# Moving the four output-projection weight chunks of cross attention out of the ring into free arena regions, with earlier prefetch of those chunks and of the first expert unit

A Trainium2 kernel in raw Bass, reviewed for correctness before it was run.

## The reference

~~~python
import jax, jax.numpy as jnp
from jax import lax
import numpy as np
D_MODEL = 1024
BATCH = 1
SEQ = 256
DEPTH = 1
CHUNK = 64
Q_BLOCK = 128
RWKV_WIDTH = D_MODEL // 2
RWKV_HEAD = 64
RWKV_HEADS = RWKV_WIDTH // RWKV_HEAD
DECAY_LORA = 64
AAA_LORA = 64
GATE_LORA = 128
DIFF_WIDTH = D_MODEL - RWKV_WIDTH
DIFF_HEAD = 64
DIFF_HEADS = DIFF_WIDTH // (2 * DIFF_HEAD)
MEM_LEN = 256
XATTN_HEADS = 4
XATTN_HEAD = D_MODEL // XATTN_HEADS
N_EXPERTS = 32
TOP_K = 4
D_FF = D_MODEL
SWIGLU_LIMIT = 7.0
SWIGLU_ALPHA = 1.702
MOE_BLOCK = 256
NORM_EPS = 1e-5
GN_EPS = 64e-5
RWKV_COL_SIZES = (RWKV_WIDTH, RWKV_WIDTH, RWKV_WIDTH, DECAY_LORA, AAA_LORA, GATE_LORA)
SHIFT_COLS = sum(RWKV_COL_SIZES)
IN_COLS = SHIFT_COLS + 3 * DIFF_WIDTH
kernel_name = "hybrid_rwkv7_diffattn_moe_block"
def rms_norm(x, g):
    xf = x.astype(jnp.float32)
    y = xf * lax.rsqrt(jnp.mean(xf * xf, axis=-1, keepdims=True) + NORM_EPS)
    return (y * g.astype(jnp.float32)).astype(x.dtype)
def token_shift(p):
    return jnp.pad(p, ((0, 0), (1, 0), (0, 0)))[:, :-1]
def split_cols(p, sizes):
    idx = np.cumsum(sizes)[:-1].tolist()
    return jnp.split(p, idx, axis=-1)
def rwkv7_group(p, mu, w0, w2, a0, a2, g2, k_k, k_a, r_k, lnx_g, lnx_b):
    B, T, _ = p.shape
    H, N = RWKV_HEADS, RWKV_HEAD
    p = p + (token_shift(p) - p) * mu
    r, k, v, wd, ad, gd = split_cols(p, RWKV_COL_SIZES)
    w = -jax.nn.softplus(-(w0 + jnp.tanh(wd) @ w2)) - 0.5
    decay = jnp.exp(-jnp.exp(w.astype(jnp.float32)))
    a = jax.nn.sigmoid(a0 + ad @ a2)
    g = jax.nn.sigmoid(gd) @ g2
    kk = (k * k_k).reshape(B, T, H, N).astype(jnp.float32)
    kk = kk / jnp.maximum(jnp.sqrt(jnp.sum(kk * kk, axis=-1, keepdims=True)), 1e-12)
    k = k * (1.0 + (a - 1.0) * k_a)
    hs = lambda t: jnp.moveaxis(t.reshape(B, T, H, N).astype(jnp.float32), 1, 0)
    rh, kh, vh, ah = hs(r), hs(k), hs(v), hs(a)
    xs = (rh, hs(decay), kh, vh, jnp.moveaxis(kk, 1, 0), ah)
    def step(S, inp):
        rt, wt, kt, vt, kkt, at = inp
        sa = jnp.einsum('bhvk,bhk->bhv', S, -kkt)
        S = S * wt[:, :, None, :] + sa[..., None] * (kkt * at)[:, :, None, :] + vt[..., None] * kt[:, :, None, :]
        return S, jnp.einsum('bhvk,bhk->bhv', S, rt)
    S0 = jnp.zeros((B, H, N, N), jnp.float32)
    _, y = lax.scan(step, S0, xs)
    mean = jnp.mean(y, axis=-1, keepdims=True)
    var = jnp.mean(jnp.square(y - mean), axis=-1, keepdims=True)
    yn = ((y - mean) * lax.rsqrt(var + GN_EPS)).reshape(T, B, H * N)
    yn = yn * lnx_g.astype(jnp.float32) + lnx_b.astype(jnp.float32)
    yn = jnp.moveaxis(yn, 0, 1).reshape(B, T, H, N)
    bonus = jnp.sum(jnp.moveaxis(rh * kh, 0, 1) * r_k.astype(jnp.float32), axis=-1, keepdims=True) * jnp.moveaxis(vh, 0, 1)
    out = (yn + bonus).reshape(B, T, H * N).astype(p.dtype) * g
    return out
def diff_attn_group(q, k, v, lam_q1, lam_k1, lam_q2, lam_k2, subln_g, lambda_init):
    B, T, _ = q.shape
    H, d = DIFF_HEADS, DIFF_HEAD
    NB = T // Q_BLOCK
    qh = jnp.transpose(q.reshape(B, T, H, 2, d), (0, 2, 3, 1, 4))
    kh = jnp.transpose(k.reshape(B, T, H, 2, d), (0, 2, 3, 1, 4))
    vh = jnp.transpose(v.reshape(B, T, H, 2 * d), (0, 2, 1, 3))
    lam = (jnp.exp(jnp.sum(lam_q1.astype(jnp.float32) * lam_k1.astype(jnp.float32)))
           - jnp.exp(jnp.sum(lam_q2.astype(jnp.float32) * lam_k2.astype(jnp.float32))) + lambda_init)
    scale = d ** -0.5
    qb = jnp.moveaxis(qh.reshape(B, H, 2, NB, Q_BLOCK, d), 3, 0)
    k_chunk = jnp.arange(T) // CHUNK
    def block(args):
        qi, bi = args
        s = jnp.einsum('bhcqd,bhckd->bhcqk', qi, kh).astype(jnp.float32) * scale
        q_chunk = (bi * Q_BLOCK + jnp.arange(Q_BLOCK)) // CHUNK
        allowed = k_chunk[None, :] <= q_chunk[:, None]
        s = jnp.where(allowed, s, -1e30)
        pr = jax.nn.softmax(s, axis=-1)
        attn = pr[:, :, 0] - lam * pr[:, :, 1]
        return jnp.einsum('bhqk,bhkd->bhqd', attn.astype(vh.dtype), vh)
    o = lax.map(block, (qb, jnp.arange(NB)))
    o = jnp.moveaxis(o, 0, 2).reshape(B, H, T, 2 * d)
    o = rms_norm(o, subln_g) * (1.0 - lambda_init)
    return jnp.transpose(o, (0, 2, 1, 3)).reshape(B, T, H * 2 * d)
def cross_attn(hn, memn, wq, wkv, wo):
    B, T, _ = hn.shape
    q = (hn @ wq).reshape(B, T, XATTN_HEADS, XATTN_HEAD)
    kv = memn @ wkv
    km, vm = jnp.split(kv, 2, axis=-1)
    km = km.reshape(B, MEM_LEN, XATTN_HEADS, XATTN_HEAD)
    vm = vm.reshape(B, MEM_LEN, XATTN_HEADS, XATTN_HEAD)
    s = jnp.einsum('bqhd,bkhd->bhqk', q, km).astype(jnp.float32) * (XATTN_HEAD ** -0.5)
    pr = jax.nn.softmax(s, axis=-1).astype(vm.dtype)
    o = jnp.einsum('bhqk,bkhd->bqhd', pr, vm).reshape(B, T, D_MODEL)
    return o @ wo
def moe(xn, router_w, router_b, w1, b1, w2, b2):
    B, T, D = xn.shape
    N = B * T
    xf = xn.reshape(N, D)
    logits = (xf @ router_w + router_b).astype(jnp.float32)
    top_v, top_i = lax.top_k(logits, TOP_K)
    gates = jax.nn.softmax(top_v, axis=-1).astype(xn.dtype)
    M = N * TOP_K
    flat_e = top_i.reshape(M).astype(jnp.int32)
    flat_tok = jnp.repeat(jnp.arange(N, dtype=jnp.int32), TOP_K)
    flat_g = gates.reshape(M)
    order = jnp.argsort(flat_e, stable=True)
    sorted_e = flat_e[order]
    counts = jnp.bincount(flat_e, length=N_EXPERTS).astype(jnp.int32)
    offsets = jnp.cumsum(counts) - counts
    padded_counts = ((counts + MOE_BLOCK - 1) // MOE_BLOCK) * MOE_BLOCK
    padded_end = jnp.cumsum(padded_counts)
    padded_off = padded_end - padded_counts
    dest = padded_off[sorted_e] + (jnp.arange(M, dtype=jnp.int32) - offsets[sorted_e])
    P = M + N_EXPERTS * MOE_BLOCK
    NBLK = P // MOE_BLOCK
    row_tok = jnp.full((P,), N, jnp.int32).at[dest].set(flat_tok[order])
    row_g = jnp.zeros((P,), xn.dtype).at[dest].set(flat_g[order])
    block_start = jnp.arange(NBLK, dtype=jnp.int32) * MOE_BLOCK
    block_e = jnp.minimum(jnp.sum(block_start[:, None] >= padded_end[None, :], axis=1), N_EXPERTS - 1)
    x_pad = jnp.concatenate([xf, jnp.zeros((1, D), xf.dtype)], axis=0)
    xin = x_pad[row_tok].reshape(NBLK, MOE_BLOCK, D)
    def expert_block(args):
        xb, e = args
        h = xb @ w1[e] + b1[e]
        gate, lin = jnp.split(h, 2, axis=-1)
        gate = jnp.minimum(gate, SWIGLU_LIMIT)
        lin = jnp.clip(lin, -SWIGLU_LIMIT, SWIGLU_LIMIT)
        act = gate * jax.nn.sigmoid(SWIGLU_ALPHA * gate) * (lin + 1.0)
        return act @ w2[e] + b2[e]
    yb = lax.map(expert_block, (xin, block_e)).reshape(P, D) * row_g[:, None]
    y = jax.ops.segment_sum(yb, row_tok, num_segments=N + 1)[:N]
    return y.reshape(B, T, D)
def setup_inputs(seed: int = 0) -> dict:
    key = jax.random.key(seed)
    ks = iter(jax.random.split(key, 40))
    L, D, E, F = DEPTH, D_MODEL, N_EXPERTS, D_FF
    nrm = lambda shape, s: jax.random.normal(next(ks), shape, jnp.float32) * s
    ratio = jnp.linspace(0.0, 1.0, RWKV_WIDTH, dtype=jnp.float32)
    return {
        "x": nrm((BATCH, SEQ, D), 1.0),
        "mem": nrm((BATCH, MEM_LEN, D), 1.0),
        "norm1_g": 1.0 + nrm((L, D), 0.02),
        "w_in": nrm((L, D, IN_COLS), D ** -0.5),
        "mu_shift": jax.random.uniform(next(ks), (L, SHIFT_COLS), jnp.float32),
        "w0": (-6.5 + 5.0 * ratio ** 0.9)[None, :] + nrm((L, RWKV_WIDTH), 0.1),
        "w2": nrm((L, DECAY_LORA, RWKV_WIDTH), 0.1 * DECAY_LORA ** -0.5),
        "a0": nrm((L, RWKV_WIDTH), 0.1),
        "a2": nrm((L, AAA_LORA, RWKV_WIDTH), AAA_LORA ** -0.5),
        "g2": nrm((L, GATE_LORA, RWKV_WIDTH), GATE_LORA ** -0.5),
        "k_k": 0.85 + nrm((L, RWKV_WIDTH), 0.02),
        "k_a": 1.0 + nrm((L, RWKV_WIDTH), 0.02),
        "r_k": nrm((L, RWKV_HEADS, RWKV_HEAD), 0.1),
        "lnx_g": 1.0 + nrm((L, RWKV_WIDTH), 0.02),
        "lnx_b": nrm((L, RWKV_WIDTH), 0.02),
        "lam_q1": nrm((L, DIFF_HEAD), 0.1),
        "lam_k1": nrm((L, DIFF_HEAD), 0.1),
        "lam_q2": nrm((L, DIFF_HEAD), 0.1),
        "lam_k2": nrm((L, DIFF_HEAD), 0.1),
        "subln_g": 1.0 + nrm((L, 2 * DIFF_HEAD), 0.02),
        "w_out": nrm((L, D, D), D ** -0.5),
        "norm2_g": 1.0 + nrm((L, D), 0.02),
        "mem_norm_g": 1.0 + nrm((L, D), 0.02),
        "wq_x": nrm((L, D, D), D ** -0.5),
        "wkv_x": nrm((L, D, 2 * D), D ** -0.5),
        "wo_x": nrm((L, D, D), D ** -0.5),
        "norm3_g": 1.0 + nrm((L, D), 0.02),
        "router_w": nrm((L, D, E), D ** -0.5),
        "router_b": nrm((L, E), 0.01),
        "moe_w1": nrm((L, E, D, 2 * F), D ** -0.5),
        "moe_b1": nrm((L, E, 2 * F), 0.01),
        "moe_w2": nrm((L, E, F, D), F ** -0.5),
        "moe_b2": nrm((L, E, D), 0.01),
        "final_g": 1.0 + nrm((D,), 0.02),
    }
def reference(x, mem, norm1_g, w_in, mu_shift, w0, w2, a0, a2, g2, k_k, k_a, r_k, lnx_g, lnx_b,
              lam_q1, lam_k1, lam_q2, lam_k2, subln_g, w_out, norm2_g, mem_norm_g, wq_x, wkv_x, wo_x,
              norm3_g, router_w, router_b, moe_w1, moe_b1, moe_w2, moe_b2, final_g):
    h = x
    for i in range(DEPTH):
        lambda_init = 0.8 - 0.6 * float(np.exp(-0.3 * i))
        xn = rms_norm(h, norm1_g[i])
        proj = xn @ w_in[i]
        p_rwkv = proj[..., :SHIFT_COLS]
        q_d, k_d, v_d = split_cols(proj[..., SHIFT_COLS:], (DIFF_WIDTH, DIFF_WIDTH, DIFF_WIDTH))
        y_rwkv = rwkv7_group(p_rwkv, mu_shift[i], w0[i], w2[i], a0[i], a2[i], g2[i],
                             k_k[i], k_a[i], r_k[i], lnx_g[i], lnx_b[i])
        y_diff = diff_attn_group(q_d, k_d, v_d, lam_q1[i], lam_k1[i], lam_q2[i], lam_k2[i],
                                 subln_g[i], lambda_init)
        h = h + jnp.concatenate([y_rwkv, y_diff], axis=-1) @ w_out[i]
        h = h + cross_attn(rms_norm(h, norm2_g[i]), rms_norm(mem, mem_norm_g[i]), wq_x[i], wkv_x[i], wo_x[i])
        h = h + moe(rms_norm(h, norm3_g[i]), router_w[i], router_b[i], moe_w1[i], moe_b1[i], moe_w2[i], moe_b2[i])
    return rms_norm(h, final_g)
_drawn_inputs = setup_inputs
def setup_inputs(seed=0):
    import zlib
    import numpy as np
    out = dict(_drawn_inputs(seed))
    spreads = {}
    factors = {'w2': 4.234,
     'k_k': 4.781,
     'k_a': 2.906,
     'lnx_g': 2.67,
     'norm2_g': 5.141,
     'mem_norm_g': 4.244,
     'moe_b1': 38.543,
     'moe_b2': 44.625,
     'final_g': 8.089,
     'norm3_g': 3.971,
     'router_b': 8.0}
    for name, (base, spread) in spreads.items():
        noise = np.random.default_rng([zlib.crc32(name.encode()), seed]).standard_normal(out[name].shape)
        drawn = base * np.exp(spread * noise) if base else spread * noise
        out[name] = __import__('jax').numpy.asarray(drawn.astype(out[name].dtype))
    for name, factor in factors.items():
        out[name] = (out[name] * factor).astype(out[name].dtype)
    return out
~~~

## The kernel before

This version passed the check below.

Parts that the change does not touch are left out, as marked.

~~~python
import itertools
from contextlib import ExitStack
import concourse.bass as bass
from concourse import mybir
F32 = mybir.dt.float32
I32 = mybir.dt.int32
U32 = mybir.dt.uint32
ALU = mybir.AluOpType
ACT = mybir.ActivationFunctionType
AX = mybir.AxisListType
P = 128
T = 256
NT = T // P
D = 1024
KC = D // P
RW = 512
NH = 8
NP = NH // 2
HD = 64
SHIFT = 3 * RW + 64 + 64 + 128
DH = 4
XH = 4
E = 32
CH = 32
NCH = T // CH
SUB = 16
F = 1024
TOPK = 4
EPS = 1e-5
GN_EPS = 64e-5
LAMBDA_INIT = 0.8 - 0.6
XSCALE = (D // XH) ** -0.5
DSCALE = 64 ** -0.5
NEG_EXP_HALF = -0.6065306597126334
SLOT = 2048
RING = 12
PRE = 3
UNIT = 4 * SLOT
SLOTS = 5
PER = 3
UNITS_ALL = PER * E
TURN = 5
SPLIT = (5, 7)
WCOL = 256
BLK = 64
PASSES = T // BLK
ROWS = [("norm1_g", KC), ("mu_shift", SHIFT // P), ("w0", 4), ("a0", 4), ("k_k", 4), ("k_a", 4), ("r_k", 4),
        ("lnx_g", 4), ("lnx_b", 4), ("norm2_g", KC), ("mem_norm_g", KC), ("norm3_g", KC), ("subln_g", 1)]
ROW = {}
NROWS = 0
# ... lines 51 to 53 left out
PRE_CHUNKS = {}
for _w, _m, _ns in (("in", "w_in", (2, 3, 6, 0, 1, 4, 5, 7, 8, 9, 10, 11, 12)), ("kv", "wkv_x", (0, 1, 2, 3, 4, 5)),
                    ("out", "w_out", range(4)), ("kv", "wkv_x", (6,)), ("wq", "wq_x", range(4)), ("kv", "wkv_x", (7,)),
                    ("wo", "wo_x", range(4))):
    for _n in _ns:
        PRE_CHUNKS[f"{_w}{_n}"] = (_m, _n)
ORDER = list(PRE_CHUNKS)
def program(nc, a, out):
    with ExitStack() as ctx:
        def sb(name, shape, dt=F32):
            return ctx.enter_context(nc.sbuf_tensor(name, shape, dt))
        sems = {}
        def sem(name):
            if name not in sems:
                sems[name] = ctx.enter_context(nc.semaphore(name))
            return sems[name]
        ring = sb("ring", [P, RING, SLOT])
        NF = 25088
        arena = sb("arena", [P, NF])
        ps = ctx.enter_context(nc.psum_tensor("ps", [P, 8, 512], F32))
        def cut(at, *shape):
# ... lines 75 to 83 left out
            if len(shape) == 4:
                v = v.rearrange("p (a b c d) -> p a b c d", a=shape[0], b=shape[1], c=shape[2])
            return v
        def side(slot, *shape):
            v = ring[:, slot:RING, :].rearrange("p a b -> p (a b)")
            n = 1
            for s in shape:
# ... lines 91 to 96 left out
            if len(shape) == 4:
                v = v.rearrange("p (a b c d) -> p a b c d", a=shape[0], b=shape[1], c=shape[2])
            return v
        H0, XT0, E0, P0, AR0, BT0, KT0, BK0, GT0, QD0 = 0, 2048, 4096, 11264, 14848, 16896, 17920, 18944, 20992, 22016
        h = cut(H0, NT, D)
        xT = cut(XT0, KC, T)
        lw, cs, aa, kk, t1, t2 = (cut(E0 + 1024 * n, NP, T) for n in range(6))
        t3 = cut(QD0 + 2048, NP, T)
        pT = cut(P0, SHIFT // P, T)
        rT, kT, vT = (pT[:, 4 * n:4 * n + 4, :] for n in range(3))
        AR = cut(AR0, NP, NT, 2, P)
        BT, KT = cut(BT0, NP, T), cut(KT0, NP, T)
# ... lines 109 to 116 left out
        LGMH = side(4, NT, NH, 4 * P)
# ... lines 118 to 121 left out
        PhiPsi = side(8, NCH, NP, 2 * HD)
        kmT = side(10, KC, T)
        memT = side(3, KC, T)
        memN = side(4, NT, D)
        vm = side(11, NT, D)
        soft = [cut(XT0 + 1024, 2, 512)] * 2 + [side(11, 2, 2, 512)[:, 1]]
        St = cut(BK0, NCH, NP, HD)
        RhT = cut(BT0, NP, T)
        Y0 = cut(KT0, NT, RW)
        Yn = cut(P0 + 1024, NT, RW)
        lamv = cut(GT0 + 256, 4, HD)
        lora = cut(QD0 + 2048, RW)
        g2s = cut(QD0 + 2560, RW)
        atT = [cut(P0 + 2048 + 512 * n, 512) for n in range(2)]
        L16, X16, w16 = (cut(E0 + 5120 + 256 * n, SUB, SUB) for n in range(3))
        rk = cut(E0 + 6144, NP, T)
        krs, kra, krb = (cut(KT0 + 256 * n, T) for n in range(3))
        odn = cut(XT0, NT, RW)
        dsq = cut(P0 + 3072, 512)
        osq = side(11, P)
        squares, squares2 = cut(P0, D), cut(P0 + D, D)
        sd = cut(P0 + 3072, NP, HD)
        bv = rT
        qx = cut(E0, KC, T)
        x2T = cut(E0 + 2048, KC, T)
        oT = cut(E0 + 2048, KC, T)
        px = [cut(P0 + 1024 * n, 2, 2, T) for n in range(XH // 2)]
        pxT = [cut(AR0 + 1024 * n, NT, 2, T) for n in range(XH // 2)]
        x3T = cut(E0, KC, T)
        R0 = E0 + 6144
        lg = cut(R0, NT, E)
# ... lines 153 to 155 left out
        b1a = cut(R0 + 448, 512)
        M0 = P0
        xe, xeT, gg, sg, ll, yy = (cut(M0 + 512 * n, 512) for n in range(6))
        ac, acT = sg, gg
        sel = cut(M0 + 3072, NT, BLK)
        selg = cut(M0 + 3200, NT, P)
        GT = cut(M0 + 3456, T)
# ... lines 163 to 167 left out
        flat = lambda v: v.rearrange("p a b -> p (a b)")
        units = [flat(ring[:, 4 * u:4 * u + 4, :]) for u in range(3)] + [cut(XT0, UNIT), cut(BT0, UNIT)]
        ident = sb("ident", [P, P])
        masks = sb("masks", [P, 4, P])
# ... lines 172 to 180 left out
        prm = sb("prm", [P, NROWS])
        rws = sb("rws", [P, KC, E])
        rbs = sb("rbs", [P, E])
        mu1 = sb("mu1", [P, SHIFT // P])
# ... lines 185 to 194 left out
        blocks = nc.dram_tensor("blocks", (2, P // SUB, NT * NH, SUB, SUB), F32, kind="Internal").ap()
# ... lines 196 to 198 left out
        def place(name, bank):
            assert name not in where
            count[bank] += 1
            where[name] = (bank, count[bank])
        def chunk(label, bank=None):
            place(label, ORDER.index(label) % 2 if bank is None else bank)
        place("x_factors", 2)
        chunk("in2")
# ... lines 207 to 238 left out
        UNITS = [(0, (0, 1, 2, 3)), (1, (0, 1)), (1, (2, 3))]
# ... lines 240 to 253 left out
        for c in range(NCH - 1):
            place(f"PP{c}", (4, 5, 6, 7)[c % 4])
        place("sc20", 0)
        place("sc21", 1)
        place("at1", 2)
        place("od1", 3)
        place("at2", 3)
        place("od2", 2)
        for i in range(NT):
            place(f"Y{i}0", 0)
            place(f"Y{i}1", 1)
            for c in range(4 * i, min(4 * i + 4, NCH - 1)):
                if c:
                    place(f"S{c}0", 6)
                    place(f"S{c}1", 7)
        chunk("kv1", 4)
        chunk("kv2", 5)
        for i in range(NT):
            place(f"odT{i}", 2 + i)
        chunk("kv3")
        chunk("kv4")
        chunk("kv5")
        for i in range(NT):
            place(f"ynT{i}", 2 + i)
        for n in range(4):
            chunk(f"out{n}")
        chunk("kv6")
        for n in range(4):
            place(f"h1T{n}", 2 + n)
        for n in range(4):
            chunk(f"wq{n}")
        for n in range(XH // 2):
            for i in range(NT):
                place(f"xs{n}{i}", 2 + 2 * n + i)
        chunk("kv7")
        for n in range(XH // 2):
            for i in range(NT):
                place(f"xp{n}{i}", (6, 4)[n] + i)
        for n in range(XH // 2):
            for m in range(2):
                place(f"xo{n}{m}", (2, 6)[n] + m)
        for n in range(4):
            chunk(f"wo{n}")
        for n in range(4):
            place(f"h2T{n}", 2 + n)
        place("logit0", 6)
        place("logit1", 7)
        place("pos", 7)
        place("gateT", 5)
        def begin(pe, name):
            b, k = where[name]
            if k > 1:
                pe.wait_ge(drained[b], k - 1)
            return ps[:, b, :]
        def done(ins, name):
            ins.then_inc(filled[where[name][0]], 1)
        def product(eng, name):
            b, k = where[name]
            eng.wait_ge(filled[b], k)
            return ps[:, b, :]
        def drain(ins, name):
            ins.then_inc(drained[where[name][0]], 1)
        def taken(eng, name):
            b, k = where[name]
            eng.wait_ge(drained[b], k)
        landed = [sem(f"slot{s}_landed") for s in range(PRE)]
        unit_landed = [sem(f"unit{u}_landed") for u in range(SLOTS)]
        uses = [len(range(u, UNITS_ALL, SLOTS)) for u in range(SLOTS)]
        eused = sem("expert_units_used")
        def gbc(name, n0, n):
            r = ROW[name] + n0
            return prm[:, r:r + n].unsqueeze(2).to_broadcast([P, n, P])
        block = ctx.enter_context(nc.Block())
        @block.sync
        def _(sp):
            for i in range(NT):
                sp.dma_start(h[:, i, :], a["x"][0, i * P:(i + 1) * P, :]).then_inc(sem(f"x{i}_in"), 16)
            sp.dma_start(xT.rearrange("p k t -> p (k t)"), a["x_turned"]).then_inc(sem("xT_in"), 16)
            sp.dma_start(prm[:, :], a["rows"]).then_inc(sem("rows_in"), 16)
            w1v, w2v = a["moe_w1"], a["moe_w2"]
            H = UNIT // 2
            def unit(n, half=None):
                e, t = n // PER, n % PER
                src, dst = (w1v[e, t] if t < 2 else w2v[e]), units[n % SLOTS]
                return (dst, src) if half is None else (dst[:, half * H:(half + 1) * H], src[:, half * H:(half + 1) * H])
            def load(n, half=None):
                sp.dma_start(*unit(n, half)).then_inc(unit_landed[n % SLOTS], 16)
            def released(n, half=1):
                e, t = n // PER, n % PER
                if t == 0:
                    sp.wait_ge(eused, 3 * e + half + 1)
                elif half == 0:
                    sp.wait_ge(eused, 3 * e + t + 1)
                else:
                    sp.wait_ge(sem("hid_filled" if t == 1 else "yy_filled"), e + 1)
            early = [1, 4]
            for n, (w, part) in enumerate(PRE_CHUNKS.values()):
                if n >= PRE:
                    product(sp, ORDER[n - PRE])
                sp.dma_start(ring[:, n % PRE, :], a[w][part]).then_inc(landed[n % PRE], 16)
                if n == 1:
                    sp.dma_start(memN[:, :, :], a["mem"][0].rearrange("(i p) d -> p i d", p=P)).then_inc(sem("mem_in"), 16)
                if n == 2:
                    sp.dma_start(memT.rearrange("p k t -> p (k t)"), a["mem_turned"]).then_inc(sem("memT_in"), 16)
                    sp.dma_start(lora[0:64, :], a["w2"][0]).then_inc(sem("lora_in"), 16)
                    sp.dma_start(lora[64:128, :], a["a2"][0]).then_inc(sem("lora_in"), 16)
                    sp.dma_start(g2s[:, :], a["g2"][0]).then_inc(sem("lora_in"), 16)
                    sp.dma_start(rws[:, :, :], a["router_w"][0].rearrange("(k p) e -> p k e", p=P)).then_inc(sem("router_in"), 16)
                    sp.dma_start(rbs[:, :], a["router_b"]).then_inc(sem("router_in"), 16)
                    sp.dma_start(lamv.rearrange("p m k -> p (m k)"), a["lam_rows"]).then_inc(sem("lam_in"), 16)
                if n >= ORDER.index("out0") + PRE and early:
                    if n == ORDER.index("out0") + PRE:
                        sp.wait_ge(sem("mixers_through"), 1)
                        sp.wait_ge(sem("yT_ready"), NT)
                    load(early.pop(0))
            assert not early
            sp.wait_ge(sem("yy_ready"), 1)
            for c in range(2):
                sp.dma_start(yy[c * BLK:c * BLK + E, :], a["moe_b2"][0][:, c * 512:(c + 1) * 512]).then_inc(sem("b2_in"), 16)
            sp.wait_ge(sem("cross_through"), 1)
            load(2)
            product(sp, "kv7")
            product(sp, "wo2")
            product(sp, "wo3")
            load(0)
            for g in range(4):
                sp.dma_start(b1a[g * E:(g + 1) * E, :], a["moe_b1"][0][:, g * 512:(g + 1) * 512]).then_inc(sem("b1_in"), 16)
            sp.dma_start(fing[:, :], a["final_g"].unsqueeze(0).to_broadcast([P, D])).then_inc(sem("fing_in"), 16)
            product(sp, "logit1")
            load(3)
            for n in range(SLOTS, UNITS_ALL - 1):
                if n in SPLIT:
                    released(n - SLOTS, 0)
                    load(n, 0)
                    released(n - SLOTS, 1)
                    sp.dma_start(*unit(n, 1)).then_inc(sem(f"unit{n}_rest_landed"), 16)
                else:
                    released(n - SLOTS)
                    load(n)
            released(UNITS_ALL - 1 - SLOTS)
            load(UNITS_ALL - 1, 0)
            sp.dma_start(*unit(UNITS_ALL - 1, 1)).then_inc(sem("last_rest_landed"), 16)
            sp.wait_ge(sem("npass_ready"), 1)
            np_ = sp.value_load(npass[0:1, 0:1], min_val=1, max_val=PASSES)
            with sp.If(np_ > 1):
                with sp.Fori(1, np_) as q:
                    sp.wait_ge(sem("yy_filled"), q * E)
                    for n in range(UNITS_ALL):
                        if n >= SLOTS:
                            e, t = (n - SLOTS) // PER, (n - SLOTS) % PER
                            if t == 0:
                                sp.wait_ge(eused, q * (3 * E) + (3 * e + 2))
                            else:
                                sp.wait_ge(sem("hid_filled" if t == 1 else "yy_filled"), q * E + (e + 1))
                        if n < UNITS_ALL - 1:
                            load(n)
                    load(UNITS_ALL - 1, 0)
                    sp.dma_start(*unit(UNITS_ALL - 1, 1)).then_inc(sem("last_rest_landed"), 16)
            for i in range(NT):
                for c in range(2):
                    sp.wait_ge(sem("y_ready"), 2 * i + c + 1)
                    sp.dma_start(out[0, i * P:(i + 1) * P, c * 512:(c + 1) * 512], h[:, i, c * 512:(c + 1) * 512])\
                      .then_inc(sem("out_written"), 16)
            sp.wait_ge(sem("out_written"), 64)
        @block.gpsimd
        def _(pool):
            g = nc.gpsimd
            n = [0]
            def link(ins):
                n[0] += 1
                ins.then_inc(sem("pool_step"), 1)
                pool.wait_ge(sem("pool_step"), n[0])
            link(g.memset(ident[:, :], 0.0))
            link(g.affine_select(out=ident[:, :], in_=ident[:, :], compare_op=ALU.not_equal, fill=1.0, base=0,
                                 pattern=[[-1, P]], channel_multiplier=1))
            pool.sem_inc(sem("ident_ready"), 1)
            g.memset(ones[:, :], 1.0).then_inc(sem("ones_ready"), 1)
            link(g.memset(onesbd[:, :], 1.0))
            link(g.affine_select(out=onesbd[:, 0:HD], in_=onesbd[:, 0:HD], compare_op=ALU.is_ge, fill=0.0, base=HD - 1,
                                 pattern=[[0, HD]], channel_multiplier=-1))
            link(g.affine_select(out=onesbd[:, HD:P], in_=onesbd[:, HD:P], compare_op=ALU.is_ge, fill=0.0, base=-HD,
                                 pattern=[[0, HD]], channel_multiplier=1))
            link(g.memset(keep[:, :], 1.0))
            link(g.memset(keep[:, 0:T:CH], 0.0))
            link(g.memset(masks[:, :, :], 1.0))
            for m in range(4):
                v = masks[:, m, :].rearrange("p (c t) -> p c t", t=CH)
                link(g.affine_select(out=v, in_=v, compare_op=ALU.is_ge, fill=0.0, base=0,
                                     pattern=[[-CH, P // CH], [0, CH]], channel_multiplier=1))
                link(g.affine_select(out=v, in_=v, compare_op=ALU.is_ge, fill=0.0, base=CH - 1 if m else SUB - 1,
                                     pattern=[[CH, P // CH], [0, CH]], channel_multiplier=-1))
                if m:
                    w = masks[:, m, :]
                    link(g.affine_select(out=w, in_=w, compare_op=ALU.is_ge, fill=0.0, base=-1 if m == 2 else 0,
                                         pattern=[[1, P]], channel_multiplier=-1))
                else:
                    link(g.affine_select(out=v, in_=v, compare_op=ALU.is_ge, fill=0.0, base=-SUB,
                                         pattern=[[0, P // CH], [1, CH]], channel_multiplier=0))
# ... lines 452 to 478 left out
        def _(act):
# ... lines 480 to 496 left out
            def copy(dst, name, view=None):
                src = product(act, name)
                drain(s.activation(dst, view(src) if view else src, ACT.Copy), name)
            two = lambda v: v.rearrange("p (a b) -> p a b", a=2)
            def unshifted(m):
# ... lines 502 to 623 left out
            for i in range(NT):
                o = product(act, f"odT{i}")
                drain(s.activation(xT[:, NP:KC, i * P:(i + 1) * P], four(o), ACT.Copy, scale=lam[:, 5:6]), f"odT{i}")
            act.wait_ge(sem("centred_ready"), 1)
            for hh in range(NH):
# ... lines 629 to 631 left out
            for m in range(2):
                copy(vm[:, :, m * WCOL:(m + 1) * WCOL], f"kv{4 + m}", two)
            o = four(product(act, "ynT1"))
            for j in range(NP):
                r = ROW["lnx_g"] + j
                ins = s.activation(xT[:, j, P:T], o[:, j, :], ACT.Identity, scale=prm[:, r:r + 1], bias=prm[:, r + 4:r + 5])
                if j < NP - 1:
                    link(ins)
            drain(ins, "ynT1")
            act.wait_ge(sem("h_ready"), 1)
            sumsq(h, 4)
            copy(vm[:, :, 2 * WCOL:3 * WCOL], "kv6", two)
            for m in range(4):
                copy(qx[:, 2 * m:2 * m + 2, :], f"wq{m}", two)
            for m in range(XH // 2):
                for i in range(NT):
                    act.wait_ge(sem("xmax_ready"), 2 * m + i + 1)
                    src = two(ps[:, where[f"xs{m}{i}"][0], :])
                    for q in range(2):
                        col = 4 * m + 2 * i + q
                        ins = s.activation(px[m][:, i, q, :], src[:, q, :], ACT.Exp, scale=st[:, 36 + i:37 + i], bias=xst[:, col:col + 1],
                                           accum_out=xst[:, 8 + col:9 + col])
                        if q == 0:
                            link(ins)
                    drain(ins, f"xs{m}{i}")
            copy(vm[:, :, 3 * WCOL:4 * WCOL], "kv7", two)
            for m in range(XH // 2):
                for q in range(2):
                    copy(oT[:, 4 * m + 2 * q:4 * m + 2 * q + 2, :], f"xo{m}{q}", two)
            act.wait_ge(sem("h_ready"), 2)
            sumsq(h, 6)
            for nm in ("wo2", "wo3", "h2T0", "h2T1"):
                taken(act, nm)
            for b in range(4):
                s.activation(ps[:, b, :], masks[:, :, :].rearrange("p a b -> p (a b)"), ACT.Copy, scale=0.0).then_inc(sem("sums_zeroed"), 1)
            act.wait_ge(sem("top_ready"), 1)
            for i in range(NT):
                s.activation(rt[:, 24 + 4 * i:28 + 4 * i], rt[:, 8 * i:8 * i + 4], ACT.Exp, bias=rt[:, 16 + i:17 + i],
                             accum_out=rt[:, 18 + i:19 + i]).then_inc(sem("gexp_ready"), 1)
            product(act, "gateT")
            s.activation(GT[:, :], ps[:, where["gateT"][0], 0:T], ACT.Copy).then_inc(sem("GT_ready"), 1)
            act.wait_ge(sem("xe_filled"), 1)
            s.activation(xe[:, :], ps[:, 6, :], ACT.Copy).then_inc(sem("xe_ready"), 1)
            act.wait_ge(sem("npass_ready"), 1)
            np_ = act.value_load(npass[0:1, 0:1], min_val=1, max_val=PASSES)
            with act.Fori(0, np_) as q:
                with act.Fori(0, E) as e:
                    it = act.snap(q * E + e)
                    act.wait_ge(sem("gate_ready"), it + 1)
                    s.activation(sg[:, :], gg[:, :], ACT.Sigmoid, scale=1.702).then_inc(sem("sig_ready"), 1)
                    act.wait_ge(sem("GT_filled"), it + 1)
                    s.activation(GT[:, :], ps[:, 7, 0:T], ACT.Copy).then_inc(sem("GT_ready"), 1)
                    act.wait_ge(sem("xe_filled"), it + 2)
                    s.activation(xe[:, :], ps[:, 6, :], ACT.Copy).then_inc(sem("xe_ready"), 1)
                    act.wait_ge(sem("acT_filled"), it + 1)
                    s.activation(acT[:, :], ps[:, 7, :], ACT.Copy).then_inc(sem("acT_ready"), 1)
            for i in range(NT):
                act.wait_ge(sem("h_ready"), 3 + i)
                s.activation(cut(P0 + i * D, D), h[:, i, :], ACT.Square, accum_out=st[:, 32 + i:33 + i]).then_inc(sem("out_stat_ready"), 1)
        @block.tensor
        def _(pe):
            t = nc.tensor
            def weights(label):
                n = ORDER.index(label)
                pe.wait_ge(landed[n % PRE], 16 * (n // PRE + 1))
                return ring[:, n % PRE, :].rearrange("p (k n) -> p k n", k=KC)
            def turned_parts(label, src, before=lambda k: None):
                w = weights(label)
                o = begin(pe, label)
                for q in range(2):
                    for k in range(KC):
                        if q == 0:
                            before(k)
                        ins = t.matmul(o[:, q * T:(q + 1) * T], w[:, k, q * P:(q + 1) * P], src[:, k, :],
                                       start=(k == 0), stop=(k == KC - 1))
                        if k == KC // 2 - 1:
                            yield
                    if q == 0:
                        yield
                done(ins, label)
                yield
            def turned(label, src, before=lambda k: None):
                for _ in turned_parts(label, src, before):
                    pass
            def natural(label, src, before=lambda i: None):
                w = weights(label)
                o = begin(pe, label)
                for i in range(NT):
                    before(i)
                    for k in range(KC):
                        ins = t.matmul(o[:, i * WCOL:(i + 1) * WCOL], src[:, k, i * P:(i + 1) * P], w[:, k, :],
                                       start=(k == 0), stop=(k == KC - 1))
                done(ins, label)
            def turn4(name, srcs):
                o = begin(pe, name)
                for q, v in enumerate(srcs):
                    ins = t.transpose(o[:, q * P:(q + 1) * P], v, ident[:, :])
                done(ins, name)
            def turn_half(s, q, src):
                for i in range(NT):
                    turn4(f"{s}T{2 * i + q}", [src[:, i, (4 * q + m) * P:(4 * q + m + 1) * P] for m in range(4)])
            def factors(nm, diag):
                pe.wait_ge(sem(f"{nm}_diag_ready"), 1)
                o = begin(pe, f"{nm}_factors")
                for i in range(NT):
                    ins = t.matmul(o[:, i * P:(i + 1) * P], ones[:, :], diag[:, i, :], start=True, stop=True)
                done(ins, f"{nm}_factors")
            pe.wait_ge(sem("ones_ready"), 1)
            factors("x", xdiag)
            turned("in2", xT, lambda k: pe.wait_ge(sem("xT_ready"), k + 1))
            turned("in3", xT)
            factors("mem", mdiag)
            turned("in6", xT)
            turned("in0", xT)
            pe.wait_ge(sem("kksq_ready"), 1)
            pe.wait_ge(sem("const_ready"), 1)
            o = begin(pe, "ksum")
            for j in range(NP):
                ins = t.matmul(o[0:NH, 0:T], hsel[:, j, :], t2[:, j, :], start=(j == 0), stop=(j == NP - 1))
            done(ins, "ksum")
            turned("in1", xT)
            pe.wait_ge(sem("lora_in"), 48)
            pe.wait_ge(sem("lora_x_ready"), 1)
            pe.wait_ge(sem("gd_ready"), 1)
            for m in range(2):
                for nm, lo, hi, lw_, rhs in (("lw", 0, 64, lora, 12), ("la", 64, 128, lora, 12), ("lg", 0, 128, g2s, 13)):
                    o = begin(pe, f"{nm}{m}")
                    for q in range(2):
                        j = 2 * m + q
                        ins = t.matmul(o[:, q * T:(q + 1) * T], lw_[lo:hi, j * P:(j + 1) * P], pT[lo:hi, rhs, :], start=True, stop=True)
                    done(ins, f"{nm}{m}")
# ... lines 763 to 876 left out
            for i in range(NT):
                chunks = [c for c in range(4 * i, 4 * i + 4) if c < NCH - 1]
                os_ = {c: begin(pe, f"PP{c}") for c in chunks}
                for j in range(NP):
                    for step, c, q in itertools.product(range(3), chunks, range(2)):
                        hh = 2 * j + q
                        col = slice(hh * HD, (hh + 1) * HD)
                        r = slice(CH * (c % 4), CH * (c % 4) + CH)
                        at = os_[c][q * HD:(q + 1) * HD, j * P + (HD if step else 0):j * P + (2 * HD if step else HD)]
                        left, right = ((Zf[r, i, hh, 0:HD], Bn[r, i, col]), (Bn[r, i, col], Zf[r, i, hh, HD:P]),
                                       (Kn[r, i, col], Vn[r, i, col]))[step]
                        ins = t.matmul(at, left, right, start=(step < 2), stop=(step != 1),
                                       tile_position=(CH * (c % 4), q * HD))
                        if step == 2 and hh == NH - 1:
                            done(ins, f"PP{c}")
                if i == 0:
# ... lines 893 to 898 left out
            for i in range(NT):
                oy = [begin(pe, f"Y{i}{q}") for q in range(2)]
                for c in range(4 * i, 4 * i + 4):
# ... lines 902 to 917 left out
                    for j in range(NP):
                        for q in range(2):
                            rows = slice(q * HD, (q + 1) * HD)
                            ins = t.matmul(oy[q][r, j * HD:(j + 1) * HD], RhT[rows, j, c * CH:(c + 1) * CH], St[rows, c, j, :],
                                           start=True, stop=True, tile_position=(q * HD, CH * (c % 4)))
                            if j == NP - 1 and c % 4 == 3:
                                done(ins, f"Y{i}{q}")
            for _ in filler:
# ... lines 926 to 953 left out
            for m in range(XH // 2):
                for i in range(NT):
# ... lines 956 to 960 left out
                    done(ins, f"xs{m}{i}")
            natural("kv7", memT)
            for m in range(4, 8):
                taken(pe, f"kv{m}")
# ... lines 965 to 978 left out
            for m in range(XH // 2):
                for q in range(2):
                    taken(pe, f"xo{m}{q}")
            t.sem_inc(sem("cross_through"), 1)
            for m in range(4):
                natural(f"wo{m}", oT)
                if m == 2:
                    pe.wait_ge(sem("h_cols_ready"), 6)
# ... lines 987 to 989 left out
            def router(q):
                for i in range(NT):
                    taken(pe, f"h2T{2 * i + q}")
                for i in range(NT):
                    for k in range(4 * q, 4 * q + 4):
                        ins = t.matmul(logits[i][:, 0:E], x3T[:, k, i * P:(i + 1) * P], rws[:, k, :], start=(k == 0),
                                       stop=(k == KC - 1))
                    if q:
                        done(ins, f"logit{i}")
# ... lines 999 to 1048 left out
            def expert(it, j, landings, q_, last=False):
                def arrived(t):
                    n = PER * j + t
                    pe.wait_ge(unit_landed[n % SLOTS], landings[n % SLOTS] * 16 + (n // SLOTS * 16 + 16))
                    if n in SPLIT:
                        pe.wait_ge(sem(f"unit{n}_rest_landed"), 16)
                    return units[n % SLOTS]
                pe.wait_ge(sem("onehot_ready"), it + 1)
                pe.wait_ge(sem("lin_read"), it + 1)
# ... lines 1058 to 1063 left out
                for u in range(2):
                    w = arrived(u)
                    for k in range(4 * u, 4 * u + 4):
                        for b in range(2):
                            for c in range(2):
                                f0 = (k % 4) * SLOT + b * F + c * 512
                                col = (k % 4) * P + (k // 4) * BLK
                                ins = t.matmul(ps[c * BLK:(c + 1) * BLK, 4 + b, :], xeT[:, col:col + BLK], w[:, f0:f0 + 512],
                                               start=False, stop=(k == KC - 1), skip_group_check=True)
                        if k in (1, 3):
                            ins.then_inc(eused, 1)
# ... lines 1075 to 1090 left out
                w = arrived(2)
                for k in range(KC):
                    col = (k % 4) * P + (k // 4) * BLK
                    for c in range(2):
                        f0 = k * D + c * 512
                        ins = t.matmul(ps[c * BLK:(c + 1) * BLK, 7, :], acT[:, col:col + BLK], w[:, f0:f0 + 512],
                                       start=(k == 0), stop=(k == KC - 1), skip_group_check=True)
                    if k == 3:
                        ins.then_inc(eused, 1)
# ... lines 1100 to 1102 left out
            def landings_before(q_, turns):
                a, b = (pe.snap(q_ * uses[s] + turns) for s in (0, 1))
                return [a] + [b] * (SLOTS - 1)
            with pe.Fori(0, np_) as q_:
                with pe.Fori(0, E // TURN) as r:
                    landings = landings_before(q_, r * PER)
                    first = pe.snap(q_ * E + r * TURN)
                    for j in range(TURN):
                        expert(pe.snap(first + j) if j else first, j, landings, q_)
                landings = landings_before(q_, E // TURN * PER)
                for j in range(E % TURN):
# ... lines 1114 to 1124 left out
        def _(dve):
# ... lines 1126 to 1152 left out
            def scale_turned(nm, dst, g, then):
                o = product(dve, f"{nm}_factors")[:, 0:T]
                for k in range(KC):
                    r = ROW[g] + k
                    ins = v.scalar_tensor_tensor(out=dst[:, k, :], in0=dst[:, k, :], scalar=prm[:, r:r + 1], in1=o,
# ... lines 1158 to 1168 left out
            scale_turned("x", xT, "norm1_g", lambda k, ins: ins.then_inc(sem("xT_ready"), 1))
            dve.wait_ge(sem("xT_ready"), KC)
            dve.sem_inc(drained[where["x_factors"][0]], 1)
            link(v.tensor_scalar(mu1[:, :], prm[:, ROW["mu_shift"]:ROW["mu_shift"] + 14], -1.0, 1.0, ALU.mult, ALU.add))
# ... lines 1173 to 1200 left out
            scale_turned("mem", memT, "mem_norm_g",
                         lambda k, ins: drain(ins, "mem_factors") if k == KC - 1 else None)
            taken(dve, "mem_factors")
            dve.sem_inc(sem("memT_ready"), 1)
# ... lines 1205 to 1430 left out
            for m in range(XH // 2):
                for i in range(NT):
# ... lines 1433 to 1438 left out
                    dlink(ins, nm)
            residual("wo", "h2", x3T, "norm3_g")
            dve.wait_ge(sem("stat_ready"), 3)
            rstd(6, 8, D, EPS)
# ... lines 1443 to 1493 left out
            r = ROW["norm3_g"]
            gains = prm[:, r:r + KC].rearrange("p (c m) -> p m c", c=2).unsqueeze(3).to_broadcast([P, 4, 2, BLK])
            def take_block():
                v.tensor_tensor(xeT[:, :].rearrange("p (m c t) -> p m c t", m=4, c=2),
# ... lines 1498 to 1541 left out
_INS = ["x", "mem", "norm1_g", "w_in", "mu_shift", "w0", "w2", "a0", "a2", "g2", "k_k", "k_a", "r_k", "lnx_g", "lnx_b",
        "lam_q1", "lam_k1", "lam_q2", "lam_k2", "subln_g", "w_out", "norm2_g", "mem_norm_g", "wq_x", "wkv_x", "wo_x",
        "norm3_g", "router_w", "router_b", "moe_w1", "moe_b1", "moe_w2", "moe_b2", "final_g"]
def kernel(**inputs):
# ... lines 1546 to 1551 left out
    def in_chunks(v):
        return v[0].reshape(KC, P, -1, WCOL).transpose(2, 1, 0, 3).reshape(-1, P, SLOT)
    packed = {name: in_chunks for name in ("wkv_x", "w_in", "w_out", "wq_x", "wo_x")} | {
        "moe_w1": lambda v: v[0].reshape(E, 2, 4, P, 2 * F).transpose(0, 1, 3, 2, 4).reshape(E, 2, P, UNIT),
        "moe_w2": lambda v: v[0].reshape(E, KC, P, D).transpose(0, 2, 1, 3).reshape(E, P, UNIT),
    }
    rows = [_np.asarray(inputs[name]).reshape(n, P) for name, n in ROWS]
    extra = {
        "x_turned": _np.asarray(inputs["x"])[0].reshape(T, KC, P).transpose(2, 1, 0).reshape(P, KC * T),
        "mem_turned": _np.asarray(inputs["mem"])[0].reshape(T, KC, P).transpose(2, 1, 0).reshape(P, KC * T),
        "rows": _np.concatenate(rows, axis=0).T,
        "router_b": _np.broadcast_to(_np.asarray(inputs["router_b"]).reshape(1, E), (P, E)),
# ... lines 1564 to 1566 left out
    for name in [n for n in _INS if n not in extra and n not in ROW and not n.startswith("lam_")] + list(extra):
        v = extra[name] if name in extra else _np.asarray(inputs[name])
        v = _np.ascontiguousarray(packed[name](v) if name in packed else v)
        arrays[f"in_{name}"] = v
        aps[name] = nc.dram_tensor(f"in_{name}", v.shape, _mybir.dt.from_np(v.dtype), kind="ExternalInput").ap()
    out = nc.dram_tensor("out_0", (1, T, D), F32, kind="ExternalOutput").ap()
    program(nc, aps, out)
    r = _run(nc, [arrays], core_ids=[0])
    return r.results[0]["out_0"]
~~~

## The change

The four `wo` chunks get homes of their own in arena space that is dead by then, so they no longer queue behind the three ring slots. The sync engine can then issue `wo0` and `wo1` once `out3` is through, `wo2` once the last `px` transposes are through, and `wo3` once cross attention is through. Because the ring is free after `kv7`, the first expert unit is loaded at that point instead of after `wo3`. Landing counts and the PE's `weights` helper keep their numbering, with `home(n)` giving the address.

~~~diff
--- before.py
+++ after.py
@@ -315,8 +315,11 @@
             ins.then_inc(drained[where[name][0]], 1)
         def taken(eng, name):
             b, k = where[name]
             eng.wait_ge(drained[b], k)
+        apart = dict(zip((f"wo{m}" for m in range(4)), (XT0, XT0 + 3 * SLOT, P0, AR0)))
+        def home(n):
+            return cut(apart[ORDER[n]], SLOT) if ORDER[n] in apart else ring[:, n % PRE, :]
         landed = [sem(f"slot{s}_landed") for s in range(PRE)]
         unit_landed = [sem(f"unit{u}_landed") for u in range(SLOTS)]
         uses = [len(range(u, UNITS_ALL, SLOTS)) for u in range(SLOTS)]
         eused = sem("expert_units_used")
@@ -347,11 +350,20 @@
                 else:
                     sp.wait_ge(sem("hid_filled" if t == 1 else "yy_filled"), e + 1)
             early = [1, 4]
             for n, (w, part) in enumerate(PRE_CHUNKS.values()):
-                if n >= PRE:
+                if n >= PRE and ORDER[n] not in apart:
                     product(sp, ORDER[n - PRE])
-                sp.dma_start(ring[:, n % PRE, :], a[w][part]).then_inc(landed[n % PRE], 16)
+                if ORDER[n] == "wo0":
+                    product(sp, "out3")
+                if ORDER[n] == "wo2":
+                    product(sp, "kv7")
+                    load(0)
+                    for i in range(NT):
+                        product(sp, f"xp1{i}")
+                if ORDER[n] == "wo3":
+                    sp.wait_ge(sem("cross_through"), 1)
+                sp.dma_start(home(n), a[w][part]).then_inc(landed[n % PRE], 16)
                 if n == 1:
                     sp.dma_start(memN[:, :, :], a["mem"][0].rearrange("(i p) d -> p i d", p=P)).then_inc(sem("mem_in"), 16)
                 if n == 2:
                     sp.dma_start(memT.rearrange("p k t -> p (k t)"), a["mem_turned"]).then_inc(sem("memT_in"), 16)
@@ -369,14 +381,10 @@
             assert not early
             sp.wait_ge(sem("yy_ready"), 1)
             for c in range(2):
                 sp.dma_start(yy[c * BLK:c * BLK + E, :], a["moe_b2"][0][:, c * 512:(c + 1) * 512]).then_inc(sem("b2_in"), 16)
-            sp.wait_ge(sem("cross_through"), 1)
             load(2)
-            product(sp, "kv7")
-            product(sp, "wo2")
             product(sp, "wo3")
-            load(0)
             for g in range(4):
                 sp.dma_start(b1a[g * E:(g + 1) * E, :], a["moe_b1"][0][:, g * 512:(g + 1) * 512]).then_inc(sem("b1_in"), 16)
             sp.dma_start(fing[:, :], a["final_g"].unsqueeze(0).to_broadcast([P, D])).then_inc(sem("fing_in"), 16)
             product(sp, "logit1")
@@ -693,9 +701,9 @@
             t = nc.tensor
             def weights(label):
                 n = ORDER.index(label)
                 pe.wait_ge(landed[n % PRE], 16 * (n // PRE + 1))
-                return ring[:, n % PRE, :].rearrange("p (k n) -> p k n", k=KC)
+                return home(n).rearrange("p (k n) -> p k n", k=KC)
             def turned_parts(label, src, before=lambda k: None):
                 w = weights(label)
                 o = begin(pe, label)
                 for q in range(2):
~~~

## The check

The check is the build for the chip, then a run in the instruction-level simulator with its race detector on. The run must end, and the outputs must be finite and agree with the reference within bounds. The ways it can end:

A. it passes
B. a data race: two accesses to the same memory (SBUF, PSUM or DRAM) that nothing orders, a PSUM bank conflict among them
C. a semaphore race: a wait that different increments can meet, or an increment or clear that is not ordered with a wait and can change what the wait sees
D. deadlock or hang: instructions wait on each other for ever, whether the build finds the cycle, the simulator stops, or the run times out
E. NaN or inf turns up in an output or on the way
F. wrong values: finite, but they differ from the reference by more than the check allows
G. a read of memory that was never written or still holds another tile's data, or an access out of bounds
H. the build refuses the kernel: no space, an operand or instruction that the hardware rules do not allow, or a check of the builder such as low-precision accumulation
I. the chip stops the program with an error

## The review, before the run

**Addresses.** `apart` gives wo0 2048..4096, wo1 8192..10240, wo2 11264..13312 and wo3 14848..16896. All lie inside the 25088-float arena, and each is a `[P, 2048]` view that `rearrange("p (k n) -> p k n")` accepts.

**wo0 on xT.** Its last visible reader is the `out` group. `product(sp, "out3")` covers that.

**wo1 on E0+4096..E0+6144.** This region held t1, t2, L16, X16 and w16, all mixer scratch. qx, x2T, oT and x3T end at E0+4096, and R0 begins at E0+6144. Safe after out3.

**wo2 on P0.** It covers squares and px. PE transposes px into `xp…`, and the code waits for both `xp1{i}`, which sit in banks 4 and 5. PE completes in order, so the xp0 transposes are covered too, assuming the hidden PE lines keep that order. The later `sumsq(h, 6)` writes P0 only after `h_ready` 2, which follows wo3. yy starts at P0+2560, clear of wo2.

**wo3 on AR0.** pxT is read by the xo matmuls, and `cross_through` is incremented after the xo drains. GT reaches 128 floats into AR0, but it is first written after gateT. Hidden MoE views in AR0 are a small unknown.

**load(0).** Unit 0 is ring slots 0..3. `product(sp, "kv7")` follows wq0..wq3 on PE, and kv7 is the last reader of memT in slot 3. Safe. load(2) still follows the `cross_through` wait.

**Deadlock.** Neither kv7, the xp1 products nor cross_through needs a `wo` chunk. The b2 load was already behind `product(wo0)`, so its new place blocks nothing. No cycle found.

**Landing semaphores: the least trusted place.** wo0..wo3 are n = 29, 30, 31, 32. They still use `landed[n % PRE]`, that is slots 2, 0, 1, 2, and PE waits for `16 * (n // PRE + 1)`.

In the old loop, `product(sp, ORDER[n - PRE])` did two jobs. It freed the ring slot, and it ensured that PE had already passed its wait on the previous DMA counted by the same semaphore. The change drops that wait for `apart` chunks. The address no longer needs it, but the semaphore does.

- landed[2]: wq2 (n=26) brings it to 144, and PE waits for 144 before wq2. wo0 (n=29) adds 16 more.
- Before issuing wo0, SP has waited only for `product(wq1)`, at n=28. The wait on `out3` was already met at n=25. Nothing says that wq2 has landed or that PE has passed its 144 wait.
- With both in flight, part of wq2's 16 completions plus part of wo0's can reach 144.
- landed[0]: wq3 (n=27) should reach 160. wo1 (n=30) is issued straight after wo0, with the same known progress, so the 160 wait can be met by wo1's increments.
- landed[1]: wo2 waits for `product(kv7)`, which is n=28 on that semaphore. This one is ordered.
- landed[2] again: wo3 waits for `cross_through`, which PE raises before `natural("wo0")` and therefore before its 160 wait. wo0 and wo3 can both be counted toward 160.

Sharing the SP queue does not repair this. The Trainium skill's DMA page says completion is not FIFO per issuing engine, and that two in-flight DMAs on one semaphore can satisfy a wait before the first has fully landed.

Timing probably makes the older chunk land first, so values would likely be right. A detector working from ordering should still object to the waits on landed[2] and landed[0]. Separate semaphores for the `wo` chunks, or keeping the consumption wait, would cure it.

**Other waits.** SP's waits on `filled` see increments from PE alone, in order, as before. `unit_landed[0]` gets its first 16 from load(0), and its next load still waits on `released`. Numerics are unchanged.

Chances: A 17%, B 6%, C 71%, D 2%, E 0.5%, F 1.5%, G 1%, H 0.5%, I 0.5%.

Forecast: C

## The result

The version failed with a semaphore race.

~~~text
SemaphoreRace: SP (I-124) increments semaphore 118:slot2_landed from 144 to 160 and is not ordered after PE (I-2434)'s wait for it >= 144, which can be met by SP (I-118) (incremented it to 144) and also by this update: on hardware the wait may pass after either.
~~~

## The repair

A later version passed the same check. Against the failing version:

~~~diff
--- before.py
+++ after.py
@@ -356,19 +356,19 @@
                 if ORDER[n] == "wo0":
                     product(sp, "out3")
                 if ORDER[n] == "wo2":
                     product(sp, "kv7")
                     load(0)
                     for i in range(NT):
                         product(sp, f"xp1{i}")
                 if ORDER[n] == "wo3":
                     sp.wait_ge(sem("cross_through"), 1)
-                sp.dma_start(home(n), a[w][part]).then_inc(landed[n % PRE], 16)
+                sp.dma_start(home(n), a[w][part]).then_inc(sem(f"{ORDER[n]}_landed") if ORDER[n] in apart else landed[n % PRE], 16)
                 if n == 1:
                     sp.dma_start(memN[:, :, :], a["mem"][0].rearrange("(i p) d -> p i d", p=P)).then_inc(sem("mem_in"), 16)
                 if n == 2:
                     sp.dma_start(memT.rearrange("p k t -> p (k t)"), a["mem_turned"]).then_inc(sem("memT_in"), 16)
                     sp.dma_start(lora[0:64, :], a["w2"][0]).then_inc(sem("lora_in"), 16)
                     sp.dma_start(lora[64:128, :], a["a2"][0]).then_inc(sem("lora_in"), 16)
                     sp.dma_start(g2s[:, :], a["g2"][0]).then_inc(sem("lora_in"), 16)
                     sp.dma_start(rws[:, :, :], a["router_w"][0].rearrange("(k p) e -> p k e", p=P)).then_inc(sem("router_in"), 16)
                     sp.dma_start(rbs[:, :], a["router_b"]).then_inc(sem("router_in"), 16)
@@ -695,19 +695,22 @@
                     s.activation(acT[:, :], ps[:, 7, :], ACT.Copy).then_inc(sem("acT_ready"), 1)
             for i in range(NT):
                 act.wait_ge(sem("h_ready"), 3 + i)
                 s.activation(cut(P0 + i * D, D), h[:, i, :], ACT.Square, accum_out=st[:, 32 + i:33 + i]).then_inc(sem("out_stat_ready"), 1)
         @block.tensor
         def _(pe):
             t = nc.tensor
             def weights(label):
                 n = ORDER.index(label)
-                pe.wait_ge(landed[n % PRE], 16 * (n // PRE + 1))
+                if label in apart:
+                    pe.wait_ge(sem(f"{label}_landed"), 16)
+                else:
+                    pe.wait_ge(landed[n % PRE], 16 * (n // PRE + 1))
                 return home(n).rearrange("p (k n) -> p k n", k=KC)
             def turned_parts(label, src, before=lambda k: None):
                 w = weights(label)
                 o = begin(pe, label)
                 for q in range(2):
                     for k in range(KC):
                         if q == 0:
                             before(k)
                         ins = t.matmul(o[:, q * T:(q + 1) * T], w[:, k, q * P:(q + 1) * P], src[:, k, :],
~~~

## Which parts matter

Each of these was run through the same check:

- only the part of the repair at lines 365 to 365 (from `sp.dma_start(home(n), a[w][part]).then_inc(landed[n % PRE], 16)`) of the failing version: deadlocked ("DeadlockException: Deadlock detected! / simulate(): machine quiescent with 10 timeline(s) still parked — deadlock: /   core 0 I-1139: parked on DeviceAcquire { device: Engine { engine: Activation, component: WAIT_STAGE }, role: OTHER, parts: DeviceParts { mask: 65535, mode: 0 } }")
- only the part of the repair at lines 704 to 704 (from `pe.wait_ge(landed[n % PRE], 16 * (n // PRE + 1))`) of the failing version: failed with a semaphore race, as before

## Why

**The counts.** `ORDER` puts wq0..wq3 at n = 24..27, kv7 at 28 and wo0..wo3 at 29..32. PE's wait is `pe.wait_ge(landed[n % PRE], 16 * (n // PRE + 1))`. On slot2_landed a threshold of 144 needs n % 3 = 2 and n // 3 = 8, so only n = 26, wq2, can be the wait in the message. The next chunk on that semaphore is n = 29, wo0, which takes it from 144 to 160.

**The lost order.** Before the change every chunk ran `product(sp, ORDER[n - PRE])`. For wo0 that was a wait for wq2's product. PE can only deliver it after passing its 144 wait, so the next increment came after that wait.

The new condition, `if n >= PRE and ORDER[n] not in apart:`, drops this for the `wo` chunks. What wo0 waits for instead is `product(sp, "out3")`. Chunk n = 25 had already made that wait, so it adds nothing. The latest PE progress SP knows of is wq1's product, awaited before kv7 at n = 28.

On SP, wq2's DMA is followed by the wait for wq0, wq3's DMA, the wait for wq1, kv7's DMA, the wait for out3 and wo0's DMA. Counting one instruction each, that is six steps, which agrees with I-118 and I-124. Nothing on this path shows that PE has passed the wq2 wait or that wq2 has landed. The 144 can be made up of part of wq2's 16 and part of wo0's. The tool puts it as whole updates: the wait can be met by wq2's and also by wo0's.

By the same reading, wo1 (n = 30) is unordered with PE's 160 wait for wq3 on slot 0, and wo3 with PE's 160 wait for wo0 on slot 2. `cross_through` is raised before PE reaches `natural("wo0")`. wo2 is ordered by `product(sp, "kv7")`. The tool message names one case, so the others are read from the code only.

**The repair.** Line 365 sends each `wo` DMA to its own `sem(f"{ORDER[n]}_landed")`, and line 704 makes PE wait there for 16. Each new semaphore has one DMA, one increment of 16 and one wait. No later increment can reach the wq2, wq3 or wo0 waits. This is a cure: 16 on the new semaphore can only mean that this chunk has landed. The ring chunks keep their counts, since n = 0..28 are unchanged.

**Both lines are needed.** With line 365 alone, slot2_landed stops at 144. PE comes to wo0's wait for 160 after SP's last increment of that semaphore, and nothing later in SP's code raises it. There is no cycle of holders, only a missing increment. The run deadlocked. The report names a parked Activation instruction, I-1139. Which of its waits that is cannot be told, but an engine downstream of the `wo` products would park.

With line 704 alone, the DMAs still increment `landed`, so the same race was reported. PE would later find wo0_landed never raised, but that run ended with the race.

The new addresses, the moved `load(0)` and the other new waits need no change: the repair leaves them as they were and passes. Keeping shared semaphores and restoring waits for the products of wq2, wq3 and wo0 before wo0, wo1 and wo3 should also order the increments, at the price of a later prefetch (not run).

## On a chip

It could do harm on a chip: PE could start the wq2 matmuls while some partitions of ring slot 2 still hold the chunk before, giving wrong values without an error. The Trainium skill's page "DMA: Bandwidth & Descriptors" says that two in-flight DMAs on one semaphore can meet a wait before the first has landed, and reports stale partitions seen on trn2 in one test program. No chip run of this kernel is shown, so how often the timing would allow it here is open.

## The review in hindsight

The review was right on the letter and on the exact pair: slot 2, wq2's 144 wait and wo0's 16 more. The deciding step was to see that `product(sp, ORDER[n - PRE])` "did two jobs", and to ask which of the two still held once the chunk had an address of its own. It then counted SP's knowledge of PE to wq1's product and saw that the out3 wait had already been met at n = 25.

It also separated wo2, which is ordered by kv7, from wo0, wo1 and wo3, and it named the cure that the later version uses.

One small weakness: "Timing probably makes the older chunk land first, so values would likely be right" is given without a reason. The issue order makes it plausible, since wq2's DMA is issued three DMAs before wo0's, but the runs shown do not test it.

## What to carry to other kernels

When a buffer gets a home of its own and a reuse wait is dropped, look for what else that wait ordered. If the DMA still increments a shared counting semaphore, every engine whose wait counts the previous DMA on it but not this one must have passed that wait first, or the issuing engine must know that the previous DMA has landed. Otherwise give the DMA its own semaphore or let the wait count both DMAs, and with its own semaphore change the increment and the wait together: here one half alone deadlocked and the other half alone still raced.
